# Input RMS norm moved from the Pool engine to a ScalarE square root and a VectorE reciprocal, with start-up DMAs and waits rearranged

A Trainium2 kernel in raw Bass, reviewed for correctness before it was run.

## The reference

~~~python
import math
import jax, jax.numpy as jnp
from jax import lax
import numpy as np
D_MODEL = 1024
BATCH = 1
SEQ = 512
DEPTH = 1
HGRN_HEADS = 4
HGRN_DK = 128
HGRN_DV = 128
HGRN_WIDTH = HGRN_HEADS * HGRN_DV
HGRN_CHUNK = 64
ATT_HEADS = 8
ATT_DH = 64
ATT_WIDTH = ATT_HEADS * ATT_DH
IDX_HEADS = 8
IDX_DIM = 64
TOPK_MAX = 256
Q_BLOCK = 128
N_BUCKETS = 32
MAX_DISTANCE = 128
MIX_WIDTH = HGRN_WIDTH + ATT_WIDTH
FFN_HIDDEN = -(-8 * D_MODEL // (3 * 256)) * 256
EPS = 1e-6
PROJ_SIZES = (HGRN_HEADS * HGRN_DK,
              HGRN_HEADS * HGRN_DK,
              HGRN_WIDTH,
              HGRN_WIDTH,
              ATT_WIDTH,
              ATT_WIDTH,
              ATT_WIDTH,
              IDX_HEADS * IDX_DIM,
              IDX_DIM,
              IDX_HEADS)
PROJ_TOTAL = sum(PROJ_SIZES)
PROJ_SPLITS = tuple(int(v) for v in np.cumsum(PROJ_SIZES)[:-1])
kernel_name = "hymba_hgrn2_dsa_sandwich_block"
def rmsnorm(x, gain):
    xf = x.astype(jnp.float32)
    xf = xf * lax.rsqrt(jnp.mean(xf * xf, axis=-1, keepdims=True) + EPS)
    return (xf * gain.astype(jnp.float32)).astype(x.dtype)
def hgrn2_mixer(q, f_logit, i, g, lb, gnorm):
    B, S, _ = q.shape
    C = HGRN_CHUNK
    nc = S // C
    f32 = jnp.float32
    qf = jax.nn.silu(q.astype(f32))
    f = lb + (1.0 - lb) * jax.nn.sigmoid(f_logit.astype(f32))
    log_f = jnp.log(f)
    kf = 1.0 - f
    vf = i.astype(f32)
    def to_chunks(t, d):
        return t.reshape(B, nc, C, HGRN_HEADS, d).transpose(1, 0, 3, 2, 4)
    xs = (to_chunks(qf, HGRN_DK), to_chunks(kf, HGRN_DK),
          to_chunks(vf, HGRN_DV), to_chunks(log_f, HGRN_DK))
    causal = jnp.tril(jnp.ones((C, C), dtype=bool))[None, None, :, :, None]
    def step(state, chunk):
        qb, kb, vb, gb = chunk
        b = jnp.cumsum(gb, axis=2)
        diff = b[:, :, :, None, :] - b[:, :, None, :, :]
        decay = jnp.exp(jnp.where(causal, diff, -jnp.inf))
        scores = jnp.einsum('bhtk,bhtsk,bhsk->bhts', qb, decay, kb)
        o = (jnp.einsum('bhts,bhsv->bhtv', scores, vb)
             + jnp.einsum('bhtk,bhkv->bhtv', qb * jnp.exp(b), state))
        b_last = b[:, :, -1:, :]
        new_state = (jnp.exp(b_last[:, :, 0, :])[..., None] * state
                     + jnp.einsum('bhsk,bhsv->bhkv', kb * jnp.exp(b_last - b), vb))
        return new_state, o
    s0 = jnp.zeros((B, HGRN_HEADS, HGRN_DK, HGRN_DV), f32)
    _, o = lax.scan(step, s0, xs)
    o = o.transpose(1, 0, 3, 2, 4).reshape(B, S, HGRN_HEADS, HGRN_DV)
    o = rmsnorm(o, gnorm).reshape(B, S, HGRN_WIDTH)
    return (o * jax.nn.silu(g.astype(f32))).astype(q.dtype)
def t5_bucket(n):
    n = jnp.maximum(n, 0)
    max_exact = N_BUCKETS // 2
    nf = jnp.maximum(n, 1).astype(jnp.float32)
    large = max_exact + (jnp.log(nf / max_exact) / math.log(MAX_DISTANCE / max_exact)
                         * (N_BUCKETS - max_exact)).astype(jnp.int32)
    large = jnp.minimum(large, N_BUCKETS - 1)
    return jnp.where(n < max_exact, n, large)
def dsa_mixer(q, k, v, q_idx, k_idx, w_idx, rel_bias):
    B, S = q.shape[0], q.shape[1]
    top = min(TOPK_MAX, S // 4)
    nb = S // Q_BLOCK
    f32 = jnp.float32
    scale = ATT_DH ** -0.5
    k_idx32 = k_idx.astype(f32) * (IDX_DIM ** -0.5)
    w32 = w_idx.astype(f32) * (IDX_HEADS ** -0.5)
    bias_tab = rel_bias.astype(f32)
    key_pos = jnp.arange(S, dtype=jnp.int32)
    gather = jax.vmap(lambda src, idx: src[idx])
    def blocks(t):
        return t.reshape((B, nb, Q_BLOCK) + t.shape[2:]).swapaxes(0, 1)
    def one_block(xs):
        qb, qib, wb, blk = xs
        qpos = blk * Q_BLOCK + jnp.arange(Q_BLOCK, dtype=jnp.int32)
        causal = key_pos[None, :] <= qpos[:, None]
        dots = jnp.einsum('bqhd,bsd->bqhs', qib.astype(f32), k_idx32)
        score = jnp.einsum('bqh,bqhs->bqs', wb, jax.nn.relu(dots))
        score = jnp.where(causal[None], score, -jnp.inf)
        _, sel = lax.top_k(score, top)
        k_sel = gather(k, sel)
        v_sel = gather(v, sel)
        dist = qpos[None, :, None] - sel
        bias = bias_tab[t5_bucket(dist)]
        logits = (jnp.einsum('bqhd,bqkhd->bqhk', qb, k_sel).astype(f32) * scale
                  + bias.transpose(0, 1, 3, 2))
        logits = jnp.where((dist >= 0)[:, :, None, :], logits, -jnp.inf)
        p = jax.nn.softmax(logits, axis=-1)
        return jnp.einsum('bqhk,bqkhd->bqhd', p.astype(v.dtype), v_sel)
    out = lax.map(one_block, (blocks(q), blocks(q_idx), blocks(w32),
                              jnp.arange(nb, dtype=jnp.int32)))
    return out.swapaxes(0, 1).reshape(B, S, ATT_WIDTH)
def setup_inputs(seed: int = 0) -> dict:
    key = jax.random.key(seed)
    ks = jax.random.split(key, 14)
    f32 = jnp.float32
    n = lambda k, shape, s: jax.random.normal(k, shape, f32) * s
    return {
        "x": n(ks[0], (BATCH, SEQ, D_MODEL), 1.0),
        "w_in": n(ks[1], (DEPTH, D_MODEL, PROJ_TOTAL), D_MODEL ** -0.5),
        "lb_logits": n(ks[2], (DEPTH + 1, HGRN_HEADS * HGRN_DK), 0.5),
        "hgrn_gnorm": 1.0 + n(ks[3], (DEPTH, HGRN_DV), 0.1),
        "rel_bias": n(ks[4], (N_BUCKETS, ATT_HEADS), 0.5),
        "w_o": n(ks[5], (DEPTH, MIX_WIDTH, D_MODEL), MIX_WIDTH ** -0.5),
        "norm_pre_mix": 1.0 + n(ks[6], (DEPTH, D_MODEL), 0.1),
        "norm_post_mix": 1.0 + n(ks[7], (DEPTH, D_MODEL), 0.1),
        "norm_pre_ffn": 1.0 + n(ks[8], (DEPTH, D_MODEL), 0.1),
        "norm_post_ffn": 1.0 + n(ks[9], (DEPTH, D_MODEL), 0.1),
        "w_gate": n(ks[10], (DEPTH, D_MODEL, FFN_HIDDEN), D_MODEL ** -0.5),
        "w_up": n(ks[11], (DEPTH, D_MODEL, FFN_HIDDEN), D_MODEL ** -0.5),
        "w_down": n(ks[12], (DEPTH, FFN_HIDDEN, D_MODEL), FFN_HIDDEN ** -0.5),
    }
def reference(x, w_in, lb_logits, hgrn_gnorm, rel_bias, w_o, norm_pre_mix, norm_post_mix,
              norm_pre_ffn, norm_post_ffn, w_gate, w_up, w_down):
    B, S, _ = x.shape
    lb_all = jnp.cumsum(jax.nn.softmax(lb_logits.astype(jnp.float32), axis=0), axis=0)
    for l in range(DEPTH):
        h = rmsnorm(x, norm_pre_mix[l])
        proj = jnp.einsum('bsd,de->bse', h, w_in[l])
        hq, hf, hi, hg, aq, ak, av, iq, ik, iw = jnp.split(proj, PROJ_SPLITS, axis=-1)
        y_a = hgrn2_mixer(hq, hf, hi, hg, lb_all[l], hgrn_gnorm[l])
        y_b = dsa_mixer(aq.reshape(B, S, ATT_HEADS, ATT_DH),
                        ak.reshape(B, S, ATT_HEADS, ATT_DH),
                        av.reshape(B, S, ATT_HEADS, ATT_DH),
                        iq.reshape(B, S, IDX_HEADS, IDX_DIM), ik, iw, rel_bias)
        y = jnp.einsum('bse,ed->bsd', jnp.concatenate([y_a, y_b.astype(y_a.dtype)], axis=-1), w_o[l])
        x = x + rmsnorm(y, norm_post_mix[l])
        h = rmsnorm(x, norm_pre_ffn[l])
        ff = jax.nn.silu(jnp.einsum('bsd,df->bsf', h, w_gate[l])) * jnp.einsum('bsd,df->bsf', h, w_up[l])
        ff = jnp.einsum('bsf,fd->bsd', ff, w_down[l])
        x = x + rmsnorm(ff, norm_post_ffn[l])
    return x
_drawn_inputs = setup_inputs
def setup_inputs(seed=0):
    import zlib
    import numpy as np
    out = dict(_drawn_inputs(seed))
    spreads = {}
    factors = {}
    for name, (base, spread) in spreads.items():
        noise = np.random.default_rng([zlib.crc32(name.encode()), seed]).standard_normal(out[name].shape)
        drawn = base * np.exp(spread * noise) if base else spread * noise
        out[name] = __import__('jax').numpy.asarray(drawn.astype(out[name].dtype))
    for name, factor in factors.items():
        out[name] = (out[name] * factor).astype(out[name].dtype)
    return out
~~~

## The kernel before

This version passed the check below.

Parts that the change does not touch are left out, as marked.

~~~python
from contextlib import ExitStack
import numpy as np
import concourse.bass as bass
from concourse import mybir
P = 128
F32 = mybir.dt.float32
F32R = mybir.dt.float32r
U32 = mybir.dt.uint32
ALU = mybir.AluOpType
ACT = mybir.ActivationFunctionType
HEADS_A, DK = 4, 128
HEADS_B, DH = 8, 64
TOPK_MAX = 256
N_BUCKETS, MAX_DISTANCE = 32, 128
EPS = 1e-6
FUTURE = -2.0e38
TAKEN = -3.0e38
CLOSED = 1.0e30
def bucket_onehot(seq):
    exact = N_BUCKETS // 2
    n = np.maximum(seq - 1 - np.arange(seq + P), 0)
    large = exact + (np.log(np.maximum(n, 1) / exact) / np.log(MAX_DISTANCE / exact)
# ... lines 23 to 25 left out
def hymba_layer(nc, x, w_in, lb_logits, hgrn_gnorm, rel_bias, w_o, norm_pre_mix, norm_post_mix,
                norm_pre_ffn, norm_post_ffn, w_gate, w_up, w_down, onehot, out):
    _, S, D = x.shape
    F = w_gate.shape[2]
    TB = S // P
    KT = D // P
    FT = F // P
    W = HEADS_A * DK
    TOP = min(TOPK_MAX, S // 4)
    assert (S, D, W, TB, KT, FT, TOP) == (512, 1024, 512, 4, 8, 22, 128)
    CH = KT * 256
    x_d, out_d = x[0], out[0]
    wi, wo, wg, wu, wd = w_in[0], w_o[0], w_gate[0], w_up[0], w_down[0]
    NEAR = 2 * P
    grow = nc.dram_tensor("bias_row", [HEADS_B, S + P], F32, kind="Internal").ap()
    vscr = nc.dram_tensor("odd_v_rows", [TB // 2, P, W], F32, kind="Internal").ap()
    vmir = nc.dram_tensor("odd_v_rows_mirror", [TB // 2, P, W], F32, kind="Internal").ap()
    x2_d = nc.dram_tensor("x2_aside", [P, TB * D], F32, kind="Internal").ap()
    gscr = nc.dram_tensor("bias_by_distance", [HEADS_B, P, NEAR + P], F32, kind="Internal").ap()
    SEG = {"f": W, "q": 0, "i": 2 * W, "g": 3 * W, "aq": 4 * W, "ak": 5 * W, "av": 6 * W, "iq": 7 * W}
    chunks = [("iq", 0), ("iq", 1), ("ikw", 0)]
    chunks += [(s, c) for s in ("f", "q", "i", "av", "g", "aq", "ak") for c in range(2)]
    J_WO = len(chunks)
    chunks += [("wo", c) for c in range(KT // 2)]
    J_FF = len(chunks)
    for c in range(FT // 2):
        chunks += [("gate", c), ("up", c)]
    J_DN = len(chunks)
    chunks += [("down", c) for c in range(FT // 2)]
    NCH = len(chunks)
    IKW = DH + HEADS_B
# ... lines 57 to 63 left out
    LEVELS = [1, 2, 4, 8, 16, 32, 64]
    G_L0 = first_group["i"] + 1
    LEVEL_AT = {G_L0 + l: l for l in range(len(LEVELS))}
    G_DIAG = G_L0 - 1
    G_ENDS, G_KEYS, G_STATE, G_REC, G_YNORM, G_YTURN, G_YGATE = (G_L0 + len(LEVELS) + n for n in (0, 1, 2, 3, 4, 8, 9))
    AHEAD = 3
    G_TOPK = first_group["f"] + 2
    UNITS = TB * HEADS_B
    DOTS = (TB - 1) * HEADS_B
    TURN_LAG, PV_LAG = 3, 5
    unit_order = [(0, h) for h in range(HEADS_B - 2)] + [(1, h) for h in range(5)] + [(0, HEADS_B - 2), (0, HEADS_B - 1)]
    unit_order += [(1, h) for h in range(5, HEADS_B)] + [(b, h) for b in range(2, TB) for h in range(HEADS_B)]
    LAST_KEYS = unit_order.index((0, HEADS_B - 2))
    BESIDE = {len(groups) - 2: (4, range(4)), len(groups) - 1: (3, range(4, 9))}
    COPY_FIRST = (LAST_KEYS - 2, LAST_KEYS)
    SB = [j for j in range(J_FF + 4, J_DN)]
    NS = len(SB)
    S_HI = CH + 3 * 512
    S_BANKS = ((4, 5, 6), (1, 2, 3))
    Y_A_AT = {23 + 2 * h: h for h in range(HEADS_A)}
    TURN_BANK = (4, 6, 4, 2)
    NB = 8
    STEPS = [("one", c) for c in range(NB)] + [("all", NB)] + [("two", c) for c in range(NB)]
    STEPS += [("all", c) for c in range(NB + 1, FT // 2)]
    ND = len(STEPS)
    MID = NB
    with ExitStack() as ctx:
        def sb(name, shape, dt=F32):
            return ctx.enter_context(nc.sbuf_tensor(name, shape, dt))
        def sem(name):
            return ctx.enter_context(nc.semaphore(name))
        PS = ctx.enter_context(nc.psum_tensor("PS", [P, 8, 512], F32))
        with ExitStack() as low:
            hT_f = low.enter_context(nc.sbuf_tensor("hT_f", [P, 2 * KT * S], F32))
        hT_hi = sb("hT_hi", [P, KT, S], F32R)
        hT_lo = sb("hT_lo", [P, KT, S], F32R)
        with ExitStack() as low:
            W_f = low.enter_context(nc.sbuf_tensor("W_f", [P, 6, CH], F32))
        with ExitStack() as low:
            W_r = low.enter_context(nc.sbuf_tensor("W_r", [P, 6, CH], F32R))
# ... lines 104 to 108 left out
        A1 = low.enter_context(nc.sbuf_tensor("A1", [P, N1], F32))
        low.close()
        with ExitStack() as low:
            low.enter_context(nc.sbuf_tensor("A1_front", [P, 6144], F32))
            QK = low.enter_context(nc.sbuf_tensor("QK", [P, 3, HEADS_B, S], F32R))
        with ExitStack() as low:
            low.enter_context(nc.sbuf_tensor("A1_most", [P, 18432], F32))
            w_x = low.enter_context(nc.sbuf_tensor("w_x", [P, 2, CH], F32R))
        ff_lo = sb("ff_lo", [P, FT, S], F32R)
        s_w = sb("s_w", [P, 2 * S_HI], F32R)
        s_t = sb("s_t", [P, 4, 1024], F32R)
        with ExitStack() as low:
            A2_r = low.enter_context(nc.sbuf_tensor("A2_r", [P, N2], F32R))
        A2 = sb("A2", [P, N2])
        with ExitStack() as low:
            ah0 = low.enter_context(nc.sbuf_tensor("ah0", [P, 1024], F32R))
        ident = sb("ident", [P, P])
        lmask = sb("lmask", [P, len(LEVELS), 2, 64])
        mirror = sb("mirror", [P, P])
        M0 = sb("M0", [P, P])
        iw = sb("iw", [P, TB, HEADS_B])
        ss = sb("ss", [P, 40])
        ms = sb("ms", [P, 40])
        rstd = sb("rstd", [P, 40])
        mhalf = sb("mhalf", [P, 16])
        lbt = sb("lbt", [P, 2, HEADS_A])
        lbw = sb("lbw", [P, 6, HEADS_A])
        gn = sb("gn", [P, 1])
        eB = sb("eB", [P, HEADS_A, TB])
        top8 = sb("top8", [P, 8])
        far = sb("far", [P, HEADS_B])
        nm = sb("nm", [P, UNITS])
        sm = sb("sm", [P, UNITS])
        al0 = sb("al0", [P, 512], F32R)
        rs = sb("rs", [P, UNITS])
        def a1(o, n):
            return A1[:, o:o + n]
        QS, QX, KS = QK[:, 0], QK[:, 1], QK[:, 2]
        gT, ya, av = a1(0, 2048), a1(2048, 2048), a1(4096, 2048)
        ROW = 96
        gain_row, gain_in_last, pick_last, iwT = A1[ROW:ROW + 1, 4096:5120], A1[0:ROW + 1, 4096:5120], A1[0:ROW + 1, 6144:6144 + P], a1(5120, 512)
        V = a1(6144, 2048)
        Z = [a1(8192, 2048), a1(10240, 2048)]
        A = a1(19456, 2048)
        Vn = a1(21504, 1024).rearrange("p (m n) -> p m n", m=2)
        Sd = a1(12288, 2048).rearrange("p (c n) -> p c n", c=TB)
        Kn = a1(14336, 1536).rearrange("p (c n) -> p c n", c=TB - 1)
        St = a1(15872, 1536).rearrange("p (c n) -> p c n", c=TB - 1)
        xin = a1(18432, 4096).rearrange("p (t d) -> p t d", t=TB)
        rl = [a1(18432, 512), a1(18944, 512), a1(3072, 512)]
        DOT_BANK = (4, 5, 7)
        BM = [a1(18432, 512), a1(18944, 512), a1(3072, 512)]
        QK_BANK = (7, 1, 0)
        Pb = [a1(19456 + 512 * i, 512) for i in range(4)]
        PT = [a1(21504 + 512 * i, 512) for i in range(2)]
# ... lines 164 to 168 left out
        DECAY = {1: bT}
# ... lines 170 to 173 left out
        DECAY[P] = eB[:, :, :].rearrange("p h c -> p (h c)")
        oh_sb, tab, g_sb = A2[0:N_BUCKETS, 4096:4736], A2[0:N_BUCKETS, 4736:4744], A2[0:HEADS_B, 4768:5408]
        gain_mid = A2[:, 4096:6144].rearrange("p (a d) -> p a d", a=2)
        sig = [A2[:, 4096:4608], A2[:, 4608:5120]]
        mixed, shared = A2[:, 5120:5632], A2[:, 5632:5888]
        fraw = [a1(f * S, S) for f in range(FT)]
        xsum = a1(4096, 2048).rearrange("p (k t) -> p k t", k=KT)
        SC = {1: A2[:, 6144:6400], 2: A2[:, 6400:6784], 3: A2[:, 6784:7296]}
        gain_out = A2[:, 6144:7168]
        raw_ikw = A2[:, 7296:7296 + KT * IKW]
        Bh = A2[:, 0:4096].rearrange("p (h c) -> p h c", h=HEADS_B)
        T_HI = {1: s_t[:, 0, :], 2: s_t[:, 1, :], 3: w_lo[:, 1, 0:1024], 4: A2_r[:, 5888:6912]}
        T_LO = {1: s_t[:, 2, :], 2: s_t[:, 3, :], 3: w_lo[:, 1, 1024:2048], 4: A2_r[:, 6912:7936]}
        T_RAW = {1: a1(20480, 1024), 2: a1(21504, 1024), 3: a1(2048, 1024), 4: A2[:, 6912:7936]}
        RING = (0, 1, 4)
        SUMS = (3, 2)
        fin = hT_f[:, 0:4 * D].rearrange("p (s n) -> p s n", s=2)
        first_sum, third_sum = hT_f[:, 6144:7168], hT_f[:, 7168:8192]
        junk = a1(18432, 1024)
        junk_mid = a1(10240, 1024)
        s_x = [sem(f"x_landed{t}") for t in range(TB)]
        s_gin = sem("gain_in_landed")
        s_ones = sem("row_of_ones")
        s_gps0 = sem("gain_in_psum")
        s_small = sem("small_landed")
        s_tab = sem("bias_table_landed")
        s_raw = [sem(f"raw_landed{i}") for i in range(2)]
        s_ikw = sem("ikw_raw_landed")
        s_raw_half = sem("first_w_half_landed")
        s_hi_half = sem("first_w_hi_half")
        s_lo_half = sem("first_w_lo_half")
        s_hi = sem("w_hi_ready")
        s_lo = sem("w_lo_ready")
        STACKED = [g for g in range(len(groups)) if groups[g][1] in ("iq", "ikw", "aq", "ak")]
        s_rows = sem("row_chunk_used")
        s_sq = sem("square_of_input")
        s_sqm = sem("square_of_row_block")
        s_sqh = sem("square_of_last_half")
        s_ss = sem("sumsq_ready")
        s_rs = sem("rstd_ready")
        s_pool = sem("pool_chain")
        s_dve = sem("dve_chain")
        s_const = sem("const_ready")
        s_hx = sem("h_ready")
        s_hps = sem("hT_psum")
        s_hhi = sem("hT_hi_ready")
        s_hlo = sem("hT_lo_ready")
        s_proj = sem("proj_done")
        s_ev = [sem(f"proj_evacuated{b}") for b in range(4)]
# ... lines 223 to 334 left out
        NORMS = [("in", t) for t in range(TB)] + [("hgrn", 0)]
        for t in range(TB):
            NORMS += [("mix", t), ("ffn", t)]
        NORMS += [("out", t) for t in range(TB)]
        def norm(kind, t):
            return NORMS.index((kind, t)) + 1
        def turned_to_sbuf(eng, u, copy):
# ... lines 342 to 365 left out
        J_IKW = 2
        def ring_of(j):
            return j if j < J_IKW else j - 1
        def raw_view(j):
            if j == J_IKW:
                return raw_ikw.rearrange("p (k n) -> p k n", k=KT)
            return view(raw[:, ring_of(j) % 2, :], j)
        def raw_landed(eng, j):
            if j == J_IKW:
                eng.wait_ge(s_ikw, 16)
            else:
                eng.wait_ge(s_raw[ring_of(j) % 2], 16 * (ring_of(j) // 2 + 1))
        W_SLOT = {J_FF - 1: 2, J_FF: 0, J_FF + 1: 1, J_FF + 2: 3, J_FF + 3: 0}
        def w_slot(j):
# ... lines 380 to 396 left out
        WL = (0, 3, 2, 4)
# ... lines 398 to 461 left out
        def early(l):
            return Z[l % 2][:, 1024:2048]
        def early_rows(t, z, e):
            return chunks_of(t, e).rearrange("p m (n u z) -> p m n u z", u=2, z=z)[:, :, :, e, :]
        def rows_of(t, z, e):
            return t.rearrange("p (m n u z) -> p m n u z", m=HEADS_A * TB // 2, u=2, z=z)[:, :, :, e, :]
        ctx.enter_context(nc.allow_non_contiguous_dma(reason="lower bounds and group gains go one per partition"))
        block = ctx.enter_context(nc.Block())
        @block.sync
        def _(sp):
            for t in range(TB):
                if t == 2:
                    sp.dma_start(raw_view(0)[:, 0:4, :], raw_src(0)[:, 0:4, :]).then_inc(s_raw_half, 16)
                sp.dma_start(xin[:, t, :], x_d[t * P:(t + 1) * P, :]).then_inc(s_x[t], 16)
            sp.dma_start(raw_view(0)[:, 4:8, :], raw_src(0)[:, 4:8, :]).then_inc(s_raw[0], 16)
            sp.dma_start(lbt[:, :, :], lb_logits.rearrange("r (h p) -> p r h", p=P)).then_inc(s_small, 16)
            sp.dma_start(gn[:, :], hgrn_gnorm.rearrange("a p -> p a")).then_inc(s_small, 16)
            sp.dma_start(far[:, :], rel_bias[N_BUCKETS - 1, :].partition_broadcast(P)).then_inc(s_far, 16)
            for j in range(1, J_FF + 4):
                if j == J_IKW:
                    sp.dma_start(raw_view(j), raw_src(j)).then_inc(s_ikw, 16)
                    continue
                if ring_of(j) >= 2:
                    sp.wait_ge(s_lo, j - 2 if j - 2 <= J_IKW else j - 1)
                sp.dma_start(raw_view(j), raw_src(j)).then_inc(s_raw[ring_of(j) % 2], 16)
            for n, j in enumerate(range(J_FF + 4, J_DN)):
                if n < 2:
                    sp.wait_ge(s_lo, j - 1)
                elif n == 2:
                    sp.wait_ge(s_gu, 8)
                else:
                    sp.wait_ge(s_gu2, 2 * (n - 2))
                sp.dma_start(view(ring3(n), j), raw_src(j)).then_inc(s_raw3[n % 3], 16)
            for d, (kind, c) in enumerate(STEPS):
                if d == 0:
                    sp.wait_ge(s_gu2, 2 * (NS - 2))
                elif d < 3:
                    sp.wait_ge(s_prod, 3 * (NS - 2 + d))
                elif d == 3:
                    sp.wait_ge(s_gu2, 2 * NS)
                else:
                    steps_done(sp, d - 3)
                x, y = [wd[(2 * c + k) * P:(2 * c + k + 1) * P, :] for k in range(2)]
                if kind == "one":
                    sp.dma_start(step_raw(d)[:, 0:D], x).then_inc(s_dw[d % 4], 16)
                    sp.dma_start(step_raw(d)[:, D:D + 512], y[:, 512:D]).then_inc(s_dw[d % 4], 16)
                elif kind == "two":
                    sp.dma_start(step_raw(d)[:, 0:D], y).then_inc(s_dw[d % 4], 16)
                else:
                    sp.dma_start(view(step_raw(d), J_DN + c), raw_src(J_DN + c)).then_inc(s_dw[d % 4], 16)
            for t in range(TB):
                for half in range(2):
                    c = slice(half * 512, (half + 1) * 512)
                    sp.wait_ge(s_fin, 2 * t + half + 1)
                    sp.dma_start(out_d[t * P:(t + 1) * P, c], x2[:, t, c]).then_inc(s_out, 16)
            sp.wait_ge(s_out, 16 * 2 * TB)
        @block.gpsimd
        def _(pool):
            n_chain = [0]
            def link(ins):
                n_chain[0] += 1
                ins.then_inc(s_pool, 1)
                pool.wait_ge(s_pool, n_chain[0])
            def inv_of(col):
                pool.tensor_tensor(rstd[:, col:col + 1], ms[:, col:col + 1], mhalf[:, 0:1], ALU.pow).then_inc(s_rs, 1)
            def inv_root(col, n, width):
                link(pool.tensor_scalar(ms[:, col:col + n], ss[:, col:col + n], 1.0 / width, EPS, ALU.mult, ALU.add))
                pool.tensor_tensor(rstd[:, col:col + n], ms[:, col:col + n], mhalf[:, 0:n], ALU.pow).then_inc(s_rs, 1)
            link(pool.memset(ident[:, :], 0.0))
            pool.affine_select(out=ident[:, :], in_=ident[:, :], compare_op=ALU.not_equal, fill=1.0, base=0,
                               pattern=[[-1, P]], channel_multiplier=1).then_inc(s_const, 1)
            pool.dma_start(tab, rel_bias).then_inc(s_tab, 16)
            pool.dma_start(oh_sb, onehot).then_inc(s_tab, 16)
            link(pool.memset(mhalf[:, :], -0.5))
            for t in range(2):
                pool.wait_ge(s_ss, norm("in", t))
                inv_of(t)
            pool.wait_ge(s_hi_half, 1)
            pool.tensor_tensor(w_split(0)[1][:, 0:4, :], raw_view(0)[:, 0:4, :], w_split(0)[0][:, 0:4, :].bitcast(F32),
                               ALU.subtract).then_inc(s_lo_half, 1)
            for t in range(2, TB):
                pool.wait_ge(s_ss, norm("in", t))
                inv_of(t)
            link(pool.memset(lmask[:, :, :, :], 1.0))
            for l, z in enumerate(LEVELS):
                for e, (first, step) in enumerate(((0, 1), (P - 1, -1))):
                    v = lmask[:, l, e, :].rearrange("p (n z) -> p n z", z=z)
                    link(pool.affine_select(out=v, in_=v, compare_op=ALU.is_ge, fill=0.0, base=first,
                                            pattern=[[-2 * z, 64 // z], [0, z]], channel_multiplier=step))
                    link(pool.affine_select(out=v, in_=v, compare_op=ALU.is_ge, fill=0.0, base=z - 1 - first,
                                            pattern=[[2 * z, 64 // z], [0, z]], channel_multiplier=-step))
            link(pool.memset(mirror[:, :], 0.0))
            link(pool.affine_select(out=mirror[:, :], in_=mirror[:, :], compare_op=ALU.not_equal, fill=1.0, base=1 - P,
                                    pattern=[[1, P]], channel_multiplier=1))
            link(pool.memset(M0[:, :], 0.0))
            pool.affine_select(out=M0[:, :], in_=M0[:, :], compare_op=ALU.is_ge, fill=CLOSED, base=0,
                               pattern=[[-1, P]], channel_multiplier=1).then_inc(s_const, 1)
            pool.wait_ge(s_grow, 16)
            pool.dma_start(gscr, grow[:, S - NEAR:S + P].unsqueeze(1).to_broadcast([HEADS_B, P, NEAR + P])).then_inc(s_gst, 16)
            for b in (1, 2, 3):
                pool.wait_ge(s_sc, 8 * b)
                v = SC[b][:, b * P:(b + 1) * P]
                pool.affine_select(out=v, in_=v, compare_op=ALU.is_ge, fill=FUTURE, base=0,
                                   pattern=[[-1, P]], channel_multiplier=1).then_inc(s_fut, 1)
            pool.wait_ge(s_dot, DOTS)
# ... lines 567 to 586 left out
            for a, gain in enumerate((norm_post_mix, norm_pre_ffn)):
                pool.dma_start(gain_mid[:, a, :], gain[0, :].partition_broadcast(P)).then_inc(s_mid, 16)
            pool.wait_ge(s_ss, norm("hgrn", 0))
            inv_root(16, 16, DK)
            pool.wait_ge(s_rs, norm("hgrn", 0))
            for h in range(HEADS_B):
                evacuated(pool, first_group["aq"] + h // 2)
# ... lines 594 to 597 left out
            for u in range(UNITS):
# ... lines 599 to 606 left out
                M = M0[:, :] if b == 0 else SC[b]
# ... lines 608 to 611 left out
            for k in range(TB):
                pool.wait_ge(s_ss, norm("mix", k))
                inv_of(4 + k)
                pool.wait_ge(s_ss, norm("ffn", k))
                inv_of(8 + k)
            pool.wait_ge(s_x2, TB)
            pool.dma_start(x2_d, A2[:, 0:TB * D]).then_inc(s_x2s, 16)
            pool.wait_ge(s_gu2, 2 * NS)
            pool.dma_start(gain_out, norm_post_ffn[0, :].partition_broadcast(P)).then_inc(s_go, 16)
            pool.wait_ge(s_x2s, 16)
            steps_done(pool, NB)
            pool.dma_start(A2[:, 0:TB * D], x2_d).then_inc(s_x2r, 16)
            for t in range(TB):
                pool.wait_ge(s_ss, norm("out", t))
                inv_of(12 + t)
        @block.scalar
        def _(act):
            def split(j):
                raw_landed(act, j)
                slot_free(act, j)
                act.activation(w_split(j)[0], raw_view(j), ACT.Copy).then_inc(s_hi, 1)
            def turn_hi(n, banks, t):
                act.wait_ge(s_hps, n + 1)
                act.activation(hT_hi[:, :, t * P:(t + 1) * P],
                               PS[:, banks:banks + 2, :].rearrange("p a (k t) -> p (a k) t", t=P),
                               ACT.Copy).then_inc(s_hhi, 1)
            act.dma_start(gain_row, norm_pre_mix).then_inc(s_gin, 16)
            def square_in(t):
                act.wait_ge(s_x[t], 16)
                if t:
                    act.wait_ge(s_sq, t)
                act.activation(ya[:, 0:D], xin[:, t, :], ACT.Square, accum_out=ss[:, t:t + 1]).then_inc(s_sq, 1)
                act.wait_ge(s_sq, t + 1)
                act.activation(ms[:, t:t + 1], ss[:, t:t + 1], ACT.Copy, scale=1.0 / D, bias=EPS).then_inc(s_ss, 1)
            def split_first_rest():
                raw_landed(act, 0)
                act.activation(w_split(0)[0][:, 4:8, :], raw_view(0)[:, 4:8, :], ACT.Copy).then_inc(s_hi, 1)
            square_in(0)
            square_in(1)
            act.wait_ge(s_gps, 1)
            act.activation(g_sb[:, 0:S], PS[0:HEADS_B, 0, :], ACT.Copy)
            act.activation(g_sb[:, S:S + P], PS[0:HEADS_B, 1, 0:P], ACT.Copy).then_inc(s_gsb, 1)
            turn_hi(0, TURN_BANK[0], 0)
            turn_hi(1, TURN_BANK[1], 1)
            square_in(2)
            square_in(3)
            split_first_rest()
            turn_hi(2, TURN_BANK[2], 2)
            turn_hi(3, TURN_BANK[3], 3)
            split(1)
            act.wait_ge(s_lbm, 1)
            act.activation(lbw[:, 1:3, :], lbt[:, :, :], ACT.Exp).then_inc(s_lbe, 1)
            act.wait_ge(s_gsb, 1)
            act.dma_start(grow, g_sb).then_inc(s_grow, 16)
            def evac(g, heads=(0, 1)):
                j, kind, c, m = groups[g]
# ... lines 668 to 671 left out
                if kind in ("iq", "aq"):
                    if kind == "aq":
                        act.wait_ge(s_o, TB)
                    for e in range(2):
                        scale = -DH ** -0.5 if kind == "aq" else 1.0
                        act.activation(QS[0:DH, 2 * h + e, :], ps[e * DH:(e + 1) * DH, :], ACT.Copy, scale=scale)
                        act.activation(QX[DH:P, 2 * h + e, :], ps[e * DH:(e + 1) * DH, :], ACT.Copy,
                                       scale=scale).then_inc(s_sth, 1)
                elif kind == "ak":
                    for e in heads:
# ... lines 682 to 723 left out
            def attend(i):
                if i in COPY_FIRST:
                    turned_to_sbuf(act, i - TURN_LAG, lambda o, p: act.activation(o, p, ACT.Copy))
                if i < UNITS:
                    b, h = unit_order[i]
                    n = (b + 1) * P
                    act.wait_ge(s_nm, i + 1)
                    act.activation(Pb[i % 4][:, 0:n], Pb[i % 4][:, 0:n], ACT.Exp, bias=nm[:, i:i + 1], scale=-1.0,
                                   accum_out=sm[:, b * HEADS_B + h:b * HEADS_B + h + 1]).then_inc(s_ex, 1)
                if (i - TURN_LAG) % 2 == 0 and TURN_LAG <= i < UNITS + TURN_LAG and i not in COPY_FIRST:
# ... lines 734 to 739 left out
            for g, (j, kind, c, m) in enumerate(groups):
# ... lines 741 to 772 left out
                if g in (G_YNORM + 1, G_YNORM + 2):
                    act.wait_ge(s_rs, norm("hgrn", 0))
                    for i in range(8 * (g - G_YNORM - 1), 8 * (g - G_YNORM)):
                        o = act.activation(ya[:, i * DK:(i + 1) * DK], ya[:, i * DK:(i + 1) * DK], ACT.Copy,
                                           scale=rstd[:, 16 + i:17 + i])
                    o.then_inc(s_yn, 1)
                if g == G_YNORM:
                    act.wait_ge(s_ya, TB)
                    for i in range(16):
# ... lines 782 to 784 left out
                        o = act.activation(junk[:, i % 8 * DK:(i % 8 + 1) * DK], ya[:, i * DK:(i + 1) * DK],
                                           ACT.Square, accum_out=ss[:, 16 + i:17 + i])
                    o.then_inc(s_ss, 1)
            for i in range(9, UNITS + PV_LAG):
                attend(i)
# ... lines 790 to 795 left out
            def mean_square(out, src, col):
                if n_squares[0]:
                    act.wait_ge(s_sqm, n_squares[0])
                act.activation(out, src, ACT.Square, accum_out=ss[:, col:col + 1]).then_inc(s_sqm, 1)
                n_squares[0] += 1
                act.wait_ge(s_sqm, n_squares[0])
                act.activation(ms[:, col:col + 1], ss[:, col:col + 1], ACT.Copy, scale=1.0 / D, bias=EPS).then_inc(s_ss, 1)
            def square_mix(k):
                act.wait_ge(s_wo, k + 1)
# ... lines 805 to 835 left out
            def pass_on(n, step):
                y, z, f = S_BANKS[n % 2]
                to, of, scale = ((PS[:, f, 256:512], PS[:, y, 0:256], -1.0), (PS[:, f, 0:256], PS[:, f, 256:512], 1.0),
                                 (PS[:, z, 0:256], PS[:, f, 256:512], -1.0))[step]
                act.wait_ge(s_prod, 3 * n + step + 1)
                act.activation(to, of, ACT.Copy, scale=scale).then_inc(s_seed, 1)
            def columns_of_step_hi(d):
                kind, c = STEPS[d]
# ... lines 844 to 928 left out
                    rows_of_step_hi(d)
                    columns_of_step_hi(d)
                else:
                    columns_of_step_hi(d)
                    rows_of_step_hi(d)
                if d == MID + 1:
                    act.wait_ge(s_acc, 1)
                    for t in range(2):
                        act.activation(first_sum[:, 512 * t:512 * (t + 1)], PS[:, 2 * t, :], ACT.Copy).then_inc(s_u, 1)
                    for t in range(2):
                        act.wait_ge(s_join, 3 + t)
                        act.activation(third_sum[:, 512 * t:512 * (t + 1)], PS[:, 4 + 2 * t, :], ACT.Copy).then_inc(s_u, 1)
            for t in range(TB - 1):
                act.wait_ge(s_dn, t + 1)
                mean_square(fin[:, t % 2, 0:D], PS[:, 2 * t:2 * t + 2, :].rearrange("p a n -> p (a n)"), 12 + t)
            t = TB - 1
            for half in range(2):
                act.wait_ge(s_dn, t + half + 1)
                act.activation(fin[:, t % 2, half * 512:(half + 1) * 512], PS[:, 2 * t + half, :], ACT.Square,
                               accum_out=ss[:, 32 + half:33 + half]).then_inc(s_sqh, 1)
                act.wait_ge(s_sqh, 2 * half + 1)
                if half == 0:
                    act.activation(ms[:, 32:33], ss[:, 32:33], ACT.Copy, scale=1.0 / D, bias=EPS).then_inc(s_sqh, 1)
                else:
                    act.activation(ms[:, 12 + t:13 + t], ss[:, 33:34], ACT.Identity, scale=1.0 / D,
                                   bias=ms[:, 32:33]).then_inc(s_ss, 1)
        @block.vector
        def _(dve):
            n_chain = [0]
            def link(ins):
                n_chain[0] += 1
                ins.then_inc(s_dve, 1)
                dve.wait_ge(s_dve, n_chain[0])
            def split(j):
                dve.wait_ge(s_hi, j + 1)
                hi, lo = w_split(j)
                dve.tensor_tensor(lo, raw_view(j), hi.bitcast(F32), ALU.subtract).then_inc(s_lo, 1)
            def turn_lo(n, banks, t):
                dve.wait_ge(s_hhi, n + 1)
                dve.tensor_tensor(hT_lo[:, :, t * P:(t + 1) * P],
                                  PS[:, banks:banks + 2, :].rearrange("p a (k t) -> p (a k) t", t=P),
                                  hT_hi[:, :, t * P:(t + 1) * P].bitcast(F32), ALU.subtract).then_inc(s_hlo, 1)
            def scale_in(t):
                dve.wait_ge(s_rs, norm("in", t))
                dve.scalar_tensor_tensor(out=xin[:, t, :], in0=xin[:, t, :], scalar=rstd[:, t:t + 1], in1=gain_in,
                                         op0=ALU.mult, op1=ALU.mult).then_inc(s_hx, 1)
            def split_first_half_hi():
                dve.wait_ge(s_raw_half, 16)
                dve.tensor_copy(w_split(0)[0][:, 0:4, :], raw_view(0)[:, 0:4, :]).then_inc(s_hi_half, 1)
            def split_first_rest_lo():
                dve.wait_ge(s_hi, 1)
                hi, lo = w_split(0)
                dve.tensor_tensor(lo[:, 4:8, :], raw_view(0)[:, 4:8, :], hi[:, 4:8, :].bitcast(F32),
                                  ALU.subtract).then_inc(s_lo, 1)
            dve.memset(gain_in_last[0:ROW, :], 0.0)
            dve.memset(pick_last[0:ROW, :], 0.0)
            dve.memset(pick_last[ROW:ROW + 1, :], 1.0).then_inc(s_ones, 1)
            gain_in = PS[:, 2:4, :].rearrange("p a n -> p (a n)")
            dve.wait_ge(s_gps0, 1)
            scale_in(0)
            scale_in(1)
            split_first_half_hi()
            turn_lo(0, TURN_BANK[0], 0)
            turn_lo(1, TURN_BANK[1], 1)
            scale_in(2)
            scale_in(3)
            split_first_rest_lo()
            turn_lo(2, TURN_BANK[2], 2)
            turn_lo(3, TURN_BANK[3], 3)
            dve.wait_ge(s_small, 32)
            link(dve.tensor_tensor(lbw[:, 0, :], lbt[:, 0, :], lbt[:, 1, :], ALU.max))
            for r in range(2):
                o = dve.tensor_tensor(lbt[:, r, :], lbt[:, r, :], lbw[:, 0, :], ALU.subtract)
            o.then_inc(s_lbm, 1)
            split(1)
            dve.wait_ge(s_lbe, 1)
            link(dve.tensor_tensor(lbw[:, 3, :], lbw[:, 1, :], lbw[:, 2, :], ALU.add))
            link(dve.reciprocal(lbw[:, 3, :], lbw[:, 3, :]))
            link(dve.tensor_tensor(lbw[:, 4, :], lbw[:, 1, :], lbw[:, 3, :], ALU.mult))
            link(dve.tensor_scalar(lbw[:, 5, :], lbw[:, 4, :], -1.0, 1.0, ALU.mult, ALU.add))
# ... lines 1009 to 1070 left out
            def stack_lo(g, heads=(0, 1)):
# ... lines 1072 to 1074 left out
                h = 2 * c + m
                scale = -DH ** -0.5 if kind == "aq" else 1.0
                for e in heads[:1] if kind == "ikw" else heads:
                    dve.wait_ge(s_sth, before + (2 if kind == "ikw" else e + 1))
# ... lines 1079 to 1084 left out
                    for t in outs[:1] if kind == "aq" else outs:
                        o = dve.scalar_tensor_tensor(out=t, in0=p, scalar=scale, in1=hi, op0=ALU.mult,
                                                     op1=ALU.subtract)
                    if g == len(groups) - 1 and e == 0:
# ... lines 1089 to 1127 left out
            def y_norm_b(b):
                u = slice(8 * b, 8 * b + 8)
                dve.wait_ge(s_ex, ended(b))
                link(dve.reciprocal(rs[:, u], sm[:, u]))
                dve.wait_ge(s_pv, ended(b))
                if b >= 2:
# ... lines 1134 to 1230 left out
            def add_mix(k):
                dve.wait_ge(s_ss, norm("mix", k))
                link(dve.tensor_tensor(scr[k], PS[:, 2 * k:2 * k + 2, :].rearrange("p a n -> p (a n)"),
                                       gain_mid[:, 0, :], ALU.mult))
                dve.wait_ge(s_rs, norm("mix", k))
                dve.scalar_tensor_tensor(out=x2[:, k, :], in0=scr[k], scalar=rstd[:, 4 + k:5 + k],
                                         in1=x2[:, k, :], op0=ALU.mult, op1=ALU.add).then_inc(s_x2, 1)
            def norm_x2(k):
                dve.wait_ge(s_rs, norm("ffn", k))
                dve.wait_ge(s_x2, k + 1)
                dve.scalar_tensor_tensor(out=scr[k], in0=x2[:, k, :], scalar=rstd[:, 8 + k:9 + k],
                                         in1=gain_mid[:, 1, :], op0=ALU.mult, op1=ALU.mult).then_inc(s_hx, 1)
            add_mix(0)
# ... lines 1244 to 1440 left out
            for t in range(TB):
                o = fin[:, t % 2, D:2 * D]
                if t < TB - 1:
                    dve.wait_ge(s_ss, norm("out", t))
                    link(dve.tensor_tensor(o, PS[:, 2 * t:2 * t + 2, :].rearrange("p a n -> p (a n)"), gain_out,
                                           ALU.mult))
                else:
                    for half in range(2):
                        c = slice(half * 512, (half + 1) * 512)
                        dve.wait_ge(s_sqh, 2 * half + 1)
                        link(dve.tensor_tensor(o[:, c], PS[:, 2 * t + half, :], gain_out[:, c], ALU.mult))
                dve.wait_ge(s_rs, norm("out", t))
                for half in range(2):
                    c = slice(half * 512, (half + 1) * 512)
                    dve.scalar_tensor_tensor(out=x2[:, t, c], in0=o[:, c], scalar=rstd[:, 12 + t:13 + t],
                                             in1=x2[:, t, c], op0=ALU.mult, op1=ALU.add).then_inc(s_fin, 1)
        @block.tensor
        def _(pe):
# ... lines 1459 to 1569 left out
            def turn_y():
                pe.wait_ge(s_yn, 2)
                for t in range(TB):
                    for h in range(HEADS_A):
                        o = pe.transpose(PS[:, 4 + t, h * P:(h + 1) * P],
                                         ya[:, t * W + h * DK:t * W + (h + 1) * DK], ident[:, :])
                    o.then_inc(s_yt, 1)
            def keep_busy(bank, n):
                for _ in range(n):
                    pe.transpose(PS[:, bank, 0:P], ident[:, :], ident[:, :])
            def turn_in(t):
                pe.wait_ge(s_hx, t + 1)
                turn(xin[:, t, :], TURN_BANK[t])
            pe.wait_ge(s_const, 1)
            keep_busy(1, 4)
            pe.wait_ge(s_ones, 1)
            pe.wait_ge(s_gin, 16)
            for half in range(2):
                o = pe.matmul(PS[:, 2 + half, :], pick_last, gain_in_last[:, half * 512:(half + 1) * 512], start=True, stop=True)
            o.then_inc(s_gps0, 1)
            pe.wait_ge(s_tab, 32)
            pe.matmul(PS[0:HEADS_B, 0, :], tab, oh_sb[:, 0:S], start=True, stop=True)
            pe.matmul(PS[0:HEADS_B, 1, 0:P], tab, oh_sb[:, S:S + P], start=True, stop=True).then_inc(s_gps, 1)
            keep_busy(7, 4)
            turn_in(0)
            turn_in(1)
            pe.wait_ge(s_gsb, 1)
            keep_busy(1, 8)
            def first_rows(half, m, w, x):
                for k in range(4 * half, 4 * half + 4):
                    pe.matmul(PS[:, m, 0:S // 2], w[:, k, m * P:(m + 1) * P], x[:, k, 0:S // 2],
                              start=(half == 0 and x is hT_hi and w is first_hi and k == 0),
                              stop=(half == 1 and x is hT_lo and k == KT - 1))
            first_hi, first_lo = w_split(0)
            pe.wait_ge(s_hi_half, 1)
            pe.wait_ge(s_hhi, 2)
            for m in range(2):
                first_rows(0, m, first_hi, hT_hi)
            pe.wait_ge(s_lo_half, 1)
            for m in range(2):
                first_rows(0, m, first_lo, hT_hi)
            pe.wait_ge(s_hlo, 2)
            for m in range(2):
                first_rows(0, m, first_hi, hT_lo)
            turn_in(2)
            pe.wait_ge(s_hi, 1)
# ... lines 1616 to 1746 left out
            GATE_UP_BANKS = {J_FF: (0, 1), J_FF + 1: (2, 3), J_FF + 2: S_BANKS[0][1:], J_FF + 3: S_BANKS[1][1:]}
# ... lines 1748 to 1870 left out
_INS = ['x', 'w_in', 'lb_logits', 'hgrn_gnorm', 'rel_bias', 'w_o', 'norm_pre_mix', 'norm_post_mix',
        'norm_pre_ffn', 'norm_post_ffn', 'w_gate', 'w_up', 'w_down']
_OUTS = [((1, 512, 1024), 'float32')]
def kernel(**inputs):
# ... lines 1875 to 1880 left out
    for name in _INS:
        a = _np.ascontiguousarray(inputs[name])
        arrays[f"in_{name}_dram"] = a
        args.append(nc.dram_tensor(f"in_{name}_dram", a.shape, _mybir.dt.from_np(a.dtype), kind="ExternalInput").ap())
    onehot = bucket_onehot(inputs["x"].shape[1])
    arrays["onehot_dram"] = onehot
    args.append(nc.dram_tensor("onehot_dram", onehot.shape, _mybir.dt.from_np(onehot.dtype),
                               kind="ExternalInput").ap())
    for i, (shape, dtype) in enumerate(_OUTS):
        dt = _mybir.dt.from_np(_np.dtype(dtype))
        args.append(nc.dram_tensor(f"out_{i}_dram", shape, dt, kind="ExternalOutput").ap())
# ... lines 1892 to 1896 left out
~~~

## The change

The change shortens the start of the layer by taking the Pool engine out of the input norm. ScalarE now computes `sqrt(ss/D + EPS)` with a per-partition epsilon column. VectorE takes the reciprocal in `scale_in` just before it scales the row block. The bias-table DMAs move to the ScalarE queue, a PE warm-up run is halved, and an explicit wait replaces ordering that the Pool chain used to give to the raw weight ring.

~~~diff
--- before.py
+++ after.py
@@ -136,8 +136,9 @@
         gn = sb("gn", [P, 1])
         eB = sb("eB", [P, HEADS_A, TB])
         top8 = sb("top8", [P, 8])
         far = sb("far", [P, HEADS_B])
+        epsilon = ms[:, 32:33]
         nm = sb("nm", [P, UNITS])
         sm = sb("sm", [P, UNITS])
         al0 = sb("al0", [P, 512], F32R)
         rs = sb("rs", [P, UNITS])
@@ -196,8 +197,9 @@
         s_ones = sem("row_of_ones")
         s_gps0 = sem("gain_in_psum")
         s_small = sem("small_landed")
         s_tab = sem("bias_table_landed")
+        s_eps = sem("epsilon_set")
         s_raw = [sem(f"raw_landed{i}") for i in range(2)]
         s_ikw = sem("ikw_raw_landed")
         s_raw_half = sem("first_w_half_landed")
         s_hi_half = sem("first_w_hi_half")
@@ -480,8 +482,10 @@
             for j in range(1, J_FF + 4):
                 if j == J_IKW:
                     sp.dma_start(raw_view(j), raw_src(j)).then_inc(s_ikw, 16)
                     continue
+                if ring_of(j) == 2:
+                    sp.wait_ge(s_lo_half, 1)
                 if ring_of(j) >= 2:
                     sp.wait_ge(s_lo, j - 2 if j - 2 <= J_IKW else j - 1)
                 sp.dma_start(raw_view(j), raw_src(j)).then_inc(s_raw[ring_of(j) % 2], 16)
             for n, j in enumerate(range(J_FF + 4, J_DN)):
@@ -529,20 +533,12 @@
                 pool.tensor_tensor(rstd[:, col:col + n], ms[:, col:col + n], mhalf[:, 0:n], ALU.pow).then_inc(s_rs, 1)
             link(pool.memset(ident[:, :], 0.0))
             pool.affine_select(out=ident[:, :], in_=ident[:, :], compare_op=ALU.not_equal, fill=1.0, base=0,
                                pattern=[[-1, P]], channel_multiplier=1).then_inc(s_const, 1)
-            pool.dma_start(tab, rel_bias).then_inc(s_tab, 16)
-            pool.dma_start(oh_sb, onehot).then_inc(s_tab, 16)
             link(pool.memset(mhalf[:, :], -0.5))
-            for t in range(2):
-                pool.wait_ge(s_ss, norm("in", t))
-                inv_of(t)
             pool.wait_ge(s_hi_half, 1)
             pool.tensor_tensor(w_split(0)[1][:, 0:4, :], raw_view(0)[:, 0:4, :], w_split(0)[0][:, 0:4, :].bitcast(F32),
                                ALU.subtract).then_inc(s_lo_half, 1)
-            for t in range(2, TB):
-                pool.wait_ge(s_ss, norm("in", t))
-                inv_of(t)
             link(pool.memset(lmask[:, :, :, :], 1.0))
             for l, z in enumerate(LEVELS):
                 for e, (first, step) in enumerate(((0, 1), (P - 1, -1))):
                     v = lmask[:, l, e, :].rearrange("p (n z) -> p n z", z=z)
@@ -635,15 +631,19 @@
                 act.activation(hT_hi[:, :, t * P:(t + 1) * P],
                                PS[:, banks:banks + 2, :].rearrange("p a (k t) -> p (a k) t", t=P),
                                ACT.Copy).then_inc(s_hhi, 1)
             act.dma_start(gain_row, norm_pre_mix).then_inc(s_gin, 16)
+            act.dma_start(oh_sb, onehot).then_inc(s_tab, 16)
+            act.dma_start(tab, rel_bias).then_inc(s_tab, 16)
             def square_in(t):
                 act.wait_ge(s_x[t], 16)
                 if t:
                     act.wait_ge(s_sq, t)
                 act.activation(ya[:, 0:D], xin[:, t, :], ACT.Square, accum_out=ss[:, t:t + 1]).then_inc(s_sq, 1)
                 act.wait_ge(s_sq, t + 1)
-                act.activation(ms[:, t:t + 1], ss[:, t:t + 1], ACT.Copy, scale=1.0 / D, bias=EPS).then_inc(s_ss, 1)
+                if t == 0:
+                    act.wait_ge(s_eps, 1)
+                act.activation(ms[:, t:t + 1], ss[:, t:t + 1], ACT.Sqrt, scale=1.0 / D, bias=epsilon).then_inc(s_ss, 1)
             def split_first_rest():
                 raw_landed(act, 0)
                 act.activation(w_split(0)[0][:, 4:8, :], raw_view(0)[:, 4:8, :], ACT.Copy).then_inc(s_hi, 1)
             square_in(0)
@@ -947,12 +947,12 @@
                 act.activation(fin[:, t % 2, half * 512:(half + 1) * 512], PS[:, 2 * t + half, :], ACT.Square,
                                accum_out=ss[:, 32 + half:33 + half]).then_inc(s_sqh, 1)
                 act.wait_ge(s_sqh, 2 * half + 1)
                 if half == 0:
-                    act.activation(ms[:, 32:33], ss[:, 32:33], ACT.Copy, scale=1.0 / D, bias=EPS).then_inc(s_sqh, 1)
+                    act.activation(ms[:, 34:35], ss[:, 32:33], ACT.Copy, scale=1.0 / D, bias=EPS).then_inc(s_sqh, 1)
                 else:
                     act.activation(ms[:, 12 + t:13 + t], ss[:, 33:34], ACT.Identity, scale=1.0 / D,
-                                   bias=ms[:, 32:33]).then_inc(s_ss, 1)
+                                   bias=ms[:, 34:35]).then_inc(s_ss, 1)
         @block.vector
         def _(dve):
             n_chain = [0]
             def link(ins):
@@ -968,8 +968,10 @@
                 dve.tensor_tensor(hT_lo[:, :, t * P:(t + 1) * P],
                                   PS[:, banks:banks + 2, :].rearrange("p a (k t) -> p (a k) t", t=P),
                                   hT_hi[:, :, t * P:(t + 1) * P].bitcast(F32), ALU.subtract).then_inc(s_hlo, 1)
             def scale_in(t):
+                dve.wait_ge(s_ss, norm("in", t))
+                dve.reciprocal(rstd[:, t:t + 1], ms[:, t:t + 1]).then_inc(s_rs, 1)
                 dve.wait_ge(s_rs, norm("in", t))
                 dve.scalar_tensor_tensor(out=xin[:, t, :], in0=xin[:, t, :], scalar=rstd[:, t:t + 1], in1=gain_in,
                                          op0=ALU.mult, op1=ALU.mult).then_inc(s_hx, 1)
             def split_first_half_hi():
@@ -979,8 +981,9 @@
                 dve.wait_ge(s_hi, 1)
                 hi, lo = w_split(0)
                 dve.tensor_tensor(lo[:, 4:8, :], raw_view(0)[:, 4:8, :], hi[:, 4:8, :].bitcast(F32),
                                   ALU.subtract).then_inc(s_lo, 1)
+            dve.memset(epsilon, EPS).then_inc(s_eps, 1)
             dve.memset(gain_in_last[0:ROW, :], 0.0)
             dve.memset(pick_last[0:ROW, :], 0.0)
             dve.memset(pick_last[ROW:ROW + 1, :], 1.0).then_inc(s_ones, 1)
             gain_in = PS[:, 2:4, :].rearrange("p a n -> p (a n)")
@@ -1589,9 +1592,9 @@
             o.then_inc(s_gps0, 1)
             pe.wait_ge(s_tab, 32)
             pe.matmul(PS[0:HEADS_B, 0, :], tab, oh_sb[:, 0:S], start=True, stop=True)
             pe.matmul(PS[0:HEADS_B, 1, 0:P], tab, oh_sb[:, S:S + P], start=True, stop=True).then_inc(s_gps, 1)
-            keep_busy(7, 4)
+            keep_busy(7, 2)
             turn_in(0)
             turn_in(1)
             pe.wait_ge(s_gsb, 1)
             keep_busy(1, 8)
~~~

## The check

The check is the build for the chip, then a run in the instruction-level simulator with its race detector on. The run must end, and the outputs must be finite and agree with the reference within bounds. The ways it can end:

A. it passes
B. a data race: two accesses to the same memory (SBUF, PSUM or DRAM) that nothing orders, a PSUM bank conflict among them
C. a semaphore race: a wait that different increments can meet, or an increment or clear that is not ordered with a wait and can change what the wait sees
D. deadlock or hang: instructions wait on each other for ever, whether the build finds the cycle, the simulator stops, or the run times out
E. NaN or inf turns up in an output or on the way
F. wrong values: finite, but they differ from the reference by more than the check allows
G. a read of memory that was never written or still holds another tile's data, or an access out of bounds
H. the build refuses the kernel: no space, an operand or instruction that the hardware rules do not allow, or a check of the builder such as low-precision accumulation
I. the chip stops the program with an error

## The review, before the run

**Raw ring slot 0 (highest risk).** Pool reads `raw_view(0)[:, 0:4, :]` for the first low half.
- The next writer of that slot is SP's load of chunk j = 3, since `ring_of(3) = 2` and 2 % 2 = 0.
- Before, `s_lo >= 1` implied Pool was done. DVE's `scale_in(2)` waited on `s_rs`, and Pool raised `s_rs` for t = 2 only after that subtraction.
- That chain is now gone. The new `if ring_of(j) == 2: sp.wait_ge(s_lo_half, 1)` restores the edge exactly where it is needed. Later trips follow in SP order.
- Chunk 1 goes to slot 1 and ikw to `raw_ikw`, so neither touches slot 0.

**Chunk 0's hi and lo weight slots.** Pool reads the hi half and writes the lo half. PE waits `s_lo_half` itself in the first-row code. Reuse goes through `slot_free`, which is not shown but should rest on PE finishing. `split_first_rest_lo` writes only columns 4:8. No edge is lost.

**`s_rs` now has two producers (least trusted place).** DVE raises it to 1..4. Pool raises it to 5 at "hgrn", then on to 17.
- Each DVE wait for t+1 ≤ 4 follows DVE's own increment.
- Pool's fifth increment needs `s_ss >= 5`, which ACT raises at `G_YNORM`.
- By then ACT has passed `turn_hi(3)`, which waits for PE's transpose. That transpose waits `s_hx >= 4`, which DVE raises after its fourth `s_rs` wait.
- So the two producers are ordered, and no early wait can be met by Pool. Totals are unchanged at 4 + 1 + 8 + 4 = 17.

**`epsilon = ms[:, 32:33]`.** DVE memsets all 128 partitions as its first instruction, and ACT waits `s_eps >= 1` at t == 0. Later trips are covered by ACT program order.
- The former user of column 32, the last half-row, now uses `ms[:, 34:35]` for both write and read, ordered by `s_sqh >= 3`.
- `ms` has 40 columns. Norms occupy 0..31, and no visible line uses 34. Lines left out remain a small doubt.

**`ms` and `rstd` columns 0..3.** ACT writes `ms` and increments `s_ss`. DVE waits `s_ss >= t+1`, takes the reciprocal with an `s_rs` increment, and waits for that increment before using `rstd` as a pointer scalar. The same-engine read after write is therefore guarded. `ss` is guarded by `s_sq >= t+1`.

**Bias table.** The two ACT DMAs raise `s_tab` to 32 and PE waits for 32, so their mutual order is irrelevant. Destinations `oh_sb` and `tab` have no earlier user in A2. Later reuse stays behind PE and `s_gps`, as before.

**Deadlock.**
- DVE `scale_in(0)` needs `s_gps0` (ident, ones and gain row) and `s_ss` 1.
- ACT `square_in(0)` needs `x` and `s_eps`.
- ACT's wait on `s_gps` needs only the tables and PE.
- DVE `scale_in(2)` needs `square_in(2)`, which follows `turn_hi(1)`. That needs transposes of blocks 0 and 1 only.
- Pool waits `s_hi_half`, which DVE raises after `scale_in(1)`. SP's new wait depends on none of its own later loads.
- No cycle appears.

**PSUM.** `keep_busy(7, 2)` writes bank 7 before `turn_in(1)` uses banks 6 and 7, both on PE. Banks 2 and 3 hold `gain_in` until `turn_in(3)`, which waits `s_hx >= 4`. Block 2 reuses banks 4 and 5 after PE's `s_hlo >= 2`. All safe.

**Build.** `Sqrt` takes a [P, 1] fp32 bias, the same pointer form as `nm[:, i:i+1]`. `ms` is allocated before the alias. One more semaphore and no SBUF are used. The DMAs are plain fp32 copies, legal on the ACT queue.

**Numerics.** 1/sqrt(mean + eps) equals pow(-0.5) to a few roundings. Per the Trainium skill's "ScalarE: Activation LUTs", square root measured up to 58 ULP off on trn2. A per-row factor that small could only flip near-tied top-k keys, with a small effect. The argument is positive and at least 1e-6, so no NaN or inf arises.

Chances: A 89%, B 3%, C 2%, D 1%, E 0.5%, F 2%, G 0.5%, H 1.5%, I 0.5%.

Forecast: A.

## The result

The version passed the check.

## An earlier try

An earlier version of this change failed with a data race:

~~~text
RaceCondition: Single-core race (core 0)
WRITE(raw) without proper synchronization with prior op READ(raw) which is Pool instruction #9, but this WRITE is only synchronized with Pool instructions through #7. The current op is SDMA packets on HWDGE queue of SP (qSPDynamicHW) engines 0,1,2,3,4,5,6,7,8,9,10,11,12,13,14,15 (#11 on engine 0).
Prior Instruction I-216 :  PL TensorTensor wait:S[first_w_hi_half]>=1 out=[dt.float32r@w_lo_set:[[4096, 128], [1, 1024]]] in=[dt.float32@raw_set:[[4096, 128], [1, 1024]], dt.float32@w_hi_set:[[4096, 128], [1, 1024]]] op=AluOpType.subtract  update:S[first_w_lo_half]++1
Current Instruction I-64 :  SP DMACopy wait:S[w_lo_ready]>=1 out=[dt.float32@raw_set:[[4096, 128], [256, 8], [1, 256]]] in=[dt.float32@in_w_in_dram_set+512:[[4168, 128], [533504, 8], [1, 256]]] queue=qSPDynamicHW mode=Copy oob_is_err=True cce_op=AluOpType.bypass single_packet=False ant_dge_precooked=True  update:S[raw_landed0]+=16
~~~

From that version to this one:

~~~diff
--- before.py
+++ after.py
@@ -477,18 +477,20 @@
                 sp.dma_start(xin[:, t, :], x_d[t * P:(t + 1) * P, :]).then_inc(s_x[t], 16)
             sp.dma_start(raw_view(0)[:, 4:8, :], raw_src(0)[:, 4:8, :]).then_inc(s_raw[0], 16)
             sp.dma_start(lbt[:, :, :], lb_logits.rearrange("r (h p) -> p r h", p=P)).then_inc(s_small, 16)
             sp.dma_start(gn[:, :], hgrn_gnorm.rearrange("a p -> p a")).then_inc(s_small, 16)
             sp.dma_start(far[:, :], rel_bias[N_BUCKETS - 1, :].partition_broadcast(P)).then_inc(s_far, 16)
             for j in range(1, J_FF + 4):
                 if j == J_IKW:
                     sp.dma_start(raw_view(j), raw_src(j)).then_inc(s_ikw, 16)
                     continue
+                if ring_of(j) == 2:
+                    sp.wait_ge(s_lo_half, 1)
                 if ring_of(j) >= 2:
                     sp.wait_ge(s_lo, j - 2 if j - 2 <= J_IKW else j - 1)
                 sp.dma_start(raw_view(j), raw_src(j)).then_inc(s_raw[ring_of(j) % 2], 16)
             for n, j in enumerate(range(J_FF + 4, J_DN)):
                 if n < 2:
                     sp.wait_ge(s_lo, j - 1)
                 elif n == 2:
                     sp.wait_ge(s_gu, 8)
                 else:
~~~

## Which parts matter

Each of these was run through the same check:

- the change without its part at lines 639 to 645 (from `def square_in(t):`) of the kernel before: deadlocked ("DeadlockException: Deadlock detected! / simulate(): machine quiescent with 56 timeline(s) still parked — deadlock: /   core 0 I-1528: parked on SemWait { wait: SyncWait { sync_type: semaphore, id: 129, ant_name: Some("hT_hi_ready"), wait_mode: sem_ge_imm, wait_value: Some(1), wait_reg: None }, receive_overhead_ns: 7 }")
- the change without its part at lines 951 to 972 (from `act.activation(ms[:, 32:33], ss[:, 32:33], ACT.Copy, scale=1.0 / D, bi`) of the kernel before: deadlocked ("DeadlockException: Deadlock detected! / simulate(): machine quiescent with 66 timeline(s) still parked — deadlock: /   core 0 I-1521: parked on SemWait { wait: SyncWait { sync_type: semaphore, id: 123, ant_name: Some("rstd_ready"), wait_mode: sem_ge_imm, wait_value: Some(1), wait_reg: None }, receive_overhead_ns: 7 }")

## Why

**The raw weight slot.** This place is settled by the earlier try and the pass taken together.
- Chunk j = 3 has `ring_of(3) = 2`, and 2 % 2 = 0, so SP loads it into the slot that chunk 0 occupies. Pool reads the first half of that slot in the subtraction that raises `s_lo_half`.
- SP's older guard is `s_lo >= 1`, which DVE raises in `split_first_rest_lo`. That function waits for `s_hi`, which comes from ACT, and does not wait for Pool.
- In the kernel before, the edge came indirectly. DVE ran `scale_in(2)` before `split_first_rest_lo`, and `scale_in(2)` waited for an `s_rs` count that Pool raised after its subtraction. Once DVE raises those counts itself, the path is gone.
- The earlier try had the same rework without the new wait. It raced: Pool's read of `raw` against the SP copy waiting on `S[w_lo_ready]>=1`.
- `if ring_of(j) == 2: sp.wait_ge(s_lo_half, 1)` closes it. `s_lo_half` is raised by the reading instruction itself. Later loads into slot 0 follow in SP's order, so one wait is enough.

**Counts 1 to 4 of `s_rs`.**
- In code order, DVE's `scale_in(0)` comes before `split_first_half_hi`. Pool's remaining increments all come after its wait on `s_hi_half`, which `split_first_half_hi` raises.
- Pool therefore cannot supply the first two counts, nor the next two, since its next count needs block 3 (below). DVE raises all four itself with `dve.reciprocal(...).then_inc(s_rs, 1)`.
- The run without the part from line 951 fits this: it stopped on `rstd_ready` with wait value 1.
- Pool's fifth count waits for `s_ss >= 5`. ACT raises that after `turn_hi(3)`, which needs PE's turn of block 3. That turn needs `s_hx >= 4`, so DVE's fourth wait is already past.
- The wait after the reciprocal also guards DVE's read of its own `rstd` column. Dropping only that wait is not run.

**The bias tables.**
- PE's `pe.wait_ge(s_tab, 32)` stands before `turn_in(0)`. ACT's `act.wait_ge(s_gps, 1)` stands after `square_in(1)` and before `turn_hi(0)`. DVE's `turn_lo(0)` waits for `turn_hi(0)`.
- The change removes Pool's two table loads and puts them on ACT, just before `def square_in(t):`.
- The run without the part from line 639 stopped with a wait for `hT_hi_ready` of 1. That fits both loads missing: PE waits for `s_tab`, ACT for PE, and DVE for ACT. Restoring the old `square_in` alone would still raise `s_ss`, so it would not explain this stop.
- ACT must issue the loads before its own wait on `s_gps`. Placing them after it would close a cycle; this is not run.

**Epsilon.**
- DVE writes column 32 as its first instruction. ACT waits for `s_eps` at t = 0, and its own order covers the other three trips.
- Without that wait, ACT's first read of the column would have nothing ordering it after the memset; this is not run.
- The last norm's move to column 34 avoids reuse of column 32. By then `square_in` has finished, so keeping column 32 might also work; this is not run. The run from line 951 stopped long before that code.

**Numerics.** The reciprocal of `sqrt(ss/D + EPS)` is the old power of -0.5 up to rounding and the error of the square root itself. The passing run shows that it stays within the bounds, but not by what margin.

**Not settled.** Neither run with a part left out tests the square root, `s_eps` or column 34. The shorter `keep_busy(7, 2)` was not tried separately either.

## On a chip

The pass leaves open how the chip's square root table rounds: the Trainium skill's "ScalarE: Activation LUTs" reports an error of up to 58 ULP for inputs in [1, 2) on trn2, and no run shown tells how close the top-k choices are to a tie. Whether the changed start-up saves time on the chip, table loads for `Sqrt` included, is shown by nothing here.

## The review in hindsight

The forecast was right. The deciding step was to ask what `s_lo >= 1` used to imply: "That chain is now gone. The new `if ring_of(j) == 2: sp.wait_ge(s_lo_half, 1)` restores the edge exactly where it is needed." The earlier try confirms the first half of that statement, and the pass with only that wait added supports the second.

The argument on the two producers of `s_rs` also holds, and the run without DVE's increments fits it.

One small gap lies in the deadlock list: "ACT's wait on `s_gps` needs only the tables and PE." The tables are now loaded by ACT itself, so what matters is that ACT issues both loads before that wait. The code shows that it does, but the review did not say so.

The review named `s_rs` as the least trusted place, although it had put the raw slot first in risk. The only race shown was at the raw slot.

## What to carry to other kernels

When work moves from one engine to another, list every semaphore the old engine raised and ask which earlier instructions of that engine those increments also covered. A buffer may have been protected only through such a path, as the raw slot was, and then needs a new ordering, such as a direct wait on its reader. Check as well that every count a wait expects still has a producer, and that an engine issues the loads it depends on before its own wait for their result.
